# A change to a kernel

A Trainium2 kernel in Tile. Each change is traced through the code before it is run; then its result is given, and at the end why.

## The inputs

From the reference program:

~~~python
D_MODEL = 1024
BATCH = 1
SEQ = 256
DEPTH = 2
HEAD_DIM = 64
A_HEADS = 8
A_KV_HEADS = 2
B_GROUPS = ((128, 1), (512, 4), (2048, 16))
B_HEADS_PER_GROUP = 4
B_HEADS = len(B_GROUPS) * B_HEADS_PER_GROUP
GRID_W = 64
ROPE_THETA = 10000.0
Q_BLOCK = 128
N_EXPERTS = 16
N_GROUPS = 4
EXPERTS_PER_GROUP = N_EXPERTS // N_GROUPS
TOP_K = 2
D_EXPERT = 256
LN_EPS = 1e-5
RMS_EPS = 1e-6
DN_ALPHA = (2.0 * DEPTH) ** 0.25
DN_BETA = (8.0 * DEPTH) ** -0.25
A_Q = A_HEADS * HEAD_DIM
A_KV = A_KV_HEADS * HEAD_DIM
B_W = B_HEADS * HEAD_DIM
B_OUT = B_HEADS_PER_GROUP * HEAD_DIM
N_IN = A_Q + 2 * A_KV + 3 * B_W + 2 * D_MODEL
IN_SPLITS = (A_Q, A_Q + A_KV, A_Q + 2 * A_KV, A_Q + 2 * A_KV + B_W,
             A_Q + 2 * A_KV + 2 * B_W, A_Q + 2 * A_KV + 3 * B_W)
N_MEM = 256
N_BRANCH = 4
BRANCH_WIDTH = D_MODEL // N_BRANCH
IN_WIDTH = 9 * BRANCH_WIDTH
RET_HEADS = BRANCH_WIDTH // HEAD_DIM
RET_CHUNK = 128
POOL_WINDOWS = (2, 4, 8, 16)
POOL_GROUPS = len(POOL_WINDOWS)
def setup_inputs(seed=0):
    out = dict(first_inputs(seed))
    for name, value in second_inputs(seed + 1).items():
        if name != "x":
            out[name + "_2"] = value
    return out
def setup_inputs(seed=0):
    import zlib
    import numpy as np
    out = dict(_drawn_inputs(seed))
    spreads = {}
    factors = {'b_ada': 2.77,
     'q_norm_g': 8.0,
     'k_norm_g': 8.0,
     'norm_mem_g_2': 8.0,
     'ret_norm_g_2': 6.711,
     'pool_scale_2': 4.303,
     'na_q_norm_g_2': 8.0,
     'na_k_norm_g_2': 8.0,
     'na_rpb_2': 64.0,
     'mem_q_norm_g_2': 8.0,
     'mem_k_norm_g_2': 8.0,
     'norm_ffn_g_2': 2.978}
    for name, (base, spread) in spreads.items():
        noise = np.random.default_rng([zlib.crc32(name.encode()), seed]).standard_normal(out[name].shape)
        drawn = base * np.exp(spread * noise) if base else spread * noise
        out[name] = __import__('jax').numpy.asarray(drawn.astype(out[name].dtype))
    for name, factor in factors.items():
        out[name] = (out[name] * factor).astype(out[name].dtype)
    return out
~~~

## The kernel

This version passes the check below. Parts that the changes do not touch are left out, as marked.

~~~python
import math
from contextlib import ExitStack
import numpy as np
import concourse.bass as bass
import concourse.tile as tile
from concourse import mybir
F = mybir.dt.float32
R = mybir.dt.float32r
I32 = mybir.dt.int32
AF = mybir.ActivationFunctionType
OP = mybir.AluOpType
AX = mybir.AxisListType
DEPTH = 2
D = 1024
S = 256
# ... lines 16 to 19 left out
RMS_EPS = 1e-6
SLOPES = [2.0 ** (-8.0 * (h + 1) / 12) for h in range(12)]
TU = ((0, 2, 3, 6), (2, 3, 4, 6))
TJ = ((1, 2, 3), (2,))
NSB = (2, 2)
# ... lines 25 to 32 left out
NB8, NRAW, NHL, NT2, NZ1 = 9, 4, 6, 6, 4
# ... lines 34 to 40 left out
CV_MK = CV_MQ + 2
CV_N = CV_MK + 2
class Block:
    def __init__(self, net, src, nk):
        self.net, self.r, self.nk = net, net.raw(src), nk
        self.parts = [None, None]
    def hi(self, i):
        net = self.net
        h = net.wh.tile([128, 1024], R, name="whi", tag="whi")
        net.nc.scalar.copy(h, self.r[:, i * 1024:(i + 1) * 1024])
        self.parts[i] = h
    def lo(self, i, eng=None):
        net, h = self.net, self.parts[i]
        l = net.wl.tile([128, 1024], R, name="wlo", tag="wlo")
        (eng or net.nc.vector).tensor_sub(l, self.r[:, i * 1024:(i + 1) * 1024], h.bitcast(F))
        self.parts[i] = (h, l)
    def split(self, i):
        self.hi(i)
        self.lo(i)
    def __call__(self, k, cs):
        n = self.nk // 2
        nc_ = 2048 // self.nk
        h, l = self.parts[k // n]
        o = (k % n) * nc_
        sl = slice(o + cs.start, o + cs.stop)
        return h[:, sl], l[:, sl]
class Chain:
    def __init__(self, net, banks, lnr, xo, z, gain=None):
        self.net, self.nc, self.banks, self.lnr, self.xo, self.zo, self.gain = net, net.nc, banks, lnr, xo, z, gain
        self.sm = net.small([128, 4], "ln_sm", 4)
# ... lines 71 to 73 left out
        hs = slice(h * 512, (h + 1) * 512)
# ... lines 75 to 83 left out
        self.nc.scalar.activation(self.xo, self.u, AF.Square, bias=self.nmu, accum_out=self.q)
    def r1(self):
        self.rs = self.net.rstd(self.q, 1, LN_EPS, 1.0 / D)
# ... lines 87 to 99 left out
        self.rs = self.net.rstd(self.mv[:, 1:2], 1, LN_EPS)
    def s1b(self):
        for h in range(2):
            hs = slice(h * 512, (h + 1) * 512)
            self.nc.vector.scalar_tensor_tensor(self.u[:, hs], self.banks[h], self.mv[:, 0:1], self.lnr[:, 0, hs],
                                                op0=OP.subtract, op1=OP.mult)
    def s2(self):
        n = 1 if self.gain is None else 2
        for h in range(n):
            hs = slice(h * 512, D // n + h * 512)
            self.nc.vector.scalar_tensor_tensor(self.xo[:, hs], self.u[:, hs], self.rs, self.lnr[:, 1, hs],
                                                op0=OP.mult, op1=OP.add, accum_out=self.sm[:, 2 + h:3 + h])
    def sq2(self):
        nc = self.nc
        if self.gain is None:
            self.q = self.net.small([128, 1], "ln_q", 4)
            self.nmu = self.net.small([128, 1], "ln_nmu", 4)
            nc.vector.tensor_scalar_mul(self.nmu, self.sm[:, 2:3], -1.0 / D)
            nc.scalar.activation(self.zo, self.xo, AF.Square, bias=self.nmu, accum_out=self.q)
        else:
            self.q = self.net.small([128, 2], "ln_q2", 4)
            for h in range(2):
                hs = slice(h * 512, (h + 1) * 512)
                nc.scalar.activation(self.zo[:, hs], self.xo[:, hs], AF.Square, scale=1.0 / 32,
                                     accum_out=self.q[:, h:h + 1])
    def r2(self):
        if self.gain is None:
            self.rs = self.net.rstd(self.q, 1, LN_EPS, 1.0 / D)
        else:
            self.rs = self.net.rstd(self.q[:, 0:1], 1, RMS_EPS, self.q[:, 1:2], OP.add)
    def z(self):
        for h in range(2):
            hs = slice(h * 512, (h + 1) * 512)
            if self.gain is None:
                self.nc.vector.tensor_scalar(self.zo[:, hs], self.xo[:, hs], self.nmu, self.rs,
                                             op0=OP.add, op1=OP.mult)
            else:
                self.nc.vector.scalar_tensor_tensor(self.zo[:, hs], self.xo[:, hs], self.rs, self.gain[:, hs],
                                                    op0=OP.mult, op1=OP.mult)
class Net:
    def __init__(self, tc, a, out, ctx, dbg=None):
        self.tc, self.nc, self.a, self.out = tc, tc.nc, a, out
        self.dbg_hook = dbg
        self.ctx = ctx
        P = lambda name, bufs, **k: ctx.enter_context(tc.tile_pool(name=name, bufs=bufs, **k))
        self.const = P("const", 1)
        self.big = P("big", NB8)
        self.wr = P("wr", NRAW)
        self.wh = P("wh", NHL)
# ... lines 149 to 155 stand in the diff
        self.sm = P("sm", 1)
        self.ps = P("ps", 1, space=bass.MemoryType.PSUM)
    def b8(self, shape, dt=F, name="b8"):
        return self.big.tile(shape, dt, name=name, tag="b8")
    def t2(self, shape, dt=F, name="t2"):
        return self.sm.tile(shape, dt, name=name, tag="t2", bufs=NT2)
    def small(self, shape, name, bufs=2, dt=F):
        return self.sm.tile(shape, dt, name=name, tag=name, bufs=bufs)
    def acc(self, name="acc"):
        return self.ps.tile([128, 512], F, name=name, tag="acc", bufs=4)
    def tp(self, name="tp"):
        return self.ps.tile([128, 512], F, name=name, tag="tp", bufs=2)
    def sb(self, name="sb"):
        return self.ps.tile([128, 512], F, name=name, tag="sb", bufs=2)
# ... lines 170 to 172 left out
    def raw(self, src):
        r = self.wr.tile([128, 2048], F, name="wraw", tag="wraw")
        self.nc.sync.dma_start(r, src)
        return r
    def wblk(self, src, nk, pool=()):
        b = Block(self, src, nk)
        for i in range(2):
            b.hi(i)
            b.lo(i, self.nc.gpsimd if i in pool else None)
        self.tick()
        return b
    def tick(self):
        if self.bg and self.bg_on:
            self.bg.pop(0)()
    def fill(self, n=1):
        for _ in range(n):
            if self.fills:
                self.fills.pop(0)()
# ... lines 191 to 195 left out
    def mm3(self, ps, l, r, first, last):
        mm = self.nc.tensor.matmul
        mm(ps, l[0], r[0], start=first, stop=False)
        mm(ps, l[0], r[1], start=False, stop=False)
        mm(ps, l[1], r[0], start=False, stop=last)
    def rstd(self, var, n, eps, scale=1.0, op=OP.mult):
# ... lines 202 to 215 left out
    def head_rstd(self, x, nh):
        nc = self.nc
        sq = self.t2([128, 512], name="sq")
        ss = self.small([128, 16], "ssq", 3)
        nc.scalar.activation(sq[:, :nh * 64], x, AF.Square)
        nc.vector.tensor_reduce(ss[:, :nh], sq[:, :nh * 64].rearrange("p (h d) -> p h d", d=64),
                                axis=AX.X, op=OP.add)
        return self.rstd(ss[:, :nh], nh, RMS_EPS, 1.0 / 64)
    def fm_pair(self):
        return self.b8([128, 8, 256], R, name="fm_hi"), self.b8([128, 8, 256], R, name="fm_lo")
    def to_fm(self, z, t, fm, scale=None, shift=None):
        for b in range(2):
            self.fm_put(self.fm_tr(z, b), t, b, fm, scale, shift)
    def fm_tr(self, z, b, ps=None):
# ... lines 230 to 253 left out
        hi, lo = fm
        ts = slice(t * 128, (t + 1) * 128)
# ... lines 256 to 258 left out
    def proj_tm(self, x, specs, nk=8, by_block=False):
        ws = []
        for srcs, ncol in specs:
# ... lines 262 to 264 left out
        banks = []
        for _, ncol in specs:
# ... lines 267 to 288 left out
    def fm_bank(self, x, get, col0, nk, nfeat=2, ps=None):
        ps = ps or self.acc()
        for i in range(nfeat):
            cs = slice(col0 + i * 128, col0 + (i + 1) * 128)
            for k in range(nk):
                self.mm3(ps[:, i * 256:(i + 1) * 256], get(k, cs), (x[0][:, k], x[1][:, k]),
                         k == 0, k == nk - 1)
        return ps
    def exps(self, s, zz, n=2, w=256, inplace=False):
        nc = self.nc
        nm = self.small([128, 4], "sm_nm", 4)
        nc.vector.tensor_reduce(nm[:, :n], s, axis=AX.X, op=OP.max, negate=True)
        p = s if inplace else self.t2([128, n, w], name="prob")
        for i in range(n):
            nc.scalar.activation(p[:, i], s[:, i], AF.Exp, bias=nm[:, i:i + 1], accum_out=zz[i])
        return p
    def share(self, p, rz):
        for i in range(p.shape[1]):
            self.nc.vector.tensor_scalar_mul(p[:, i], p[:, i], rz[:, i:i + 1])
    def p_fm(self, p):
        q = self.tp()
        for t in range(2):
            for c in range(2):
                self.nc.tensor.transpose(q[:, c * 256 + t * 128:c * 256 + (t + 1) * 128],
                                         p[:, t, c * 128:(c + 1) * 128], self.ident)
        pt = self.t2([128, 2, 256], name="pt")
        self.nc.scalar.copy(pt, q.rearrange("p (c q) -> p c q", c=2))
        return pt
    def two_heads(self, o, pts, vs):
        n = len(pts[0])
        for c in range(n):
            for i in range(2):
                self.nc.tensor.matmul(o[i * 64:(i + 1) * 64], vs[i][c], pts[i][c], start=(c == 0), stop=(c == n - 1))
    def split_to(self, hi, lo, ps, scale=None):
        nc = self.nc
        if scale is None:
            nc.scalar.copy(hi, ps)
            nc.vector.tensor_sub(lo, ps, hi.bitcast(F))
        else:
            nc.scalar.activation(hi, ps, AF.Copy, scale=scale)
            nc.vector.scalar_tensor_tensor(lo, ps, scale, hi.bitcast(F), op0=OP.mult, op1=OP.subtract)
    def setup(self):
# ... lines 331 to 333 left out
        self.ident = C([128, 128], "ident")
        self.x = self.b8([128, 2, D], name="x")
        nc.sync.dma_start(self.cv, a["cv"])
        nc.gpsimd.dma_start(self.ident, a["k_ident"])
        self.iota = C([128, 128], "iota")
        self.tril = C([128, 128], "tril", R)
# ... lines 340 to 342 left out
        self.ones_r = C([128, 128], "ones", R)
        nc.vector.memset(self.ones_r.bitcast(F), 1.0)
        self.ones = self.ones_r.bitcast(F)
        self.mhalf = C([128, 16], "mhalf")
        nc.vector.memset(self.mhalf, -0.5)
        self.cond = C([128, 8], "cond")
        nc.scalar.activation(self.cond, self.cv[:, CV_C:CV_C + 8], AF.Silu)
        self.wrt = C([128, 8, NE], "wrt")
        nc.gpsimd.dma_start(self.wrt, self.rows(a["w_router"], 0, 8, 0, NE))
        self.rbias = C([128, NE], "rbias")
        nc.gpsimd.dma_start(self.rbias, bass.AP(tensor=a["router_bias"].tensor, offset=0,
                                                ap=[[0, 128], [1, NE]]))
    def ada_piece(self, l, pc, fin, row=False):
        nc = self.nc
        box = {}
        def load(k):
            if k == 0:
                box["acc"] = self.sm.tile([128, D], F, name="ada_acc", tag="s4b", bufs=2)
                if row:
                    nc.gpsimd.memset(box["acc"], 0.0)
                    nc.gpsimd.dma_start(box["acc"][0:1, :],
# ... lines 364 to 392 stand in the diff
        bc = CV_BADA + 48 * l + 8 * j + f0
        nc.vector.scalar_tensor_tensor(dst[:, f0:f0 + n], ps[:, :n], float(plus), self.cv[:, bc:bc + n],
                                       op0=OP.add, op1=OP.add)
    def ada_row(self, acc, scale):
# ... lines 397 to 403 stand in the diff
    def ada_mod1(self, l):
        self.mod1 = (self.small([128, 8], "sh1", 2), self.small([128, 8], "sc1", 2))
        sh, sc = self.mod1
        def fin(b, acc):
            self.ada_cols(l, acc, sh, 4 * b, 4, 0, 0, 0)
            self.ada_cols(l, acc, sc, 4 * b, 4, 512, 1, 1)
        return [self.ada_piece(l, b, lambda acc, b=b: fin(b, acc)) for b in range(2)]
    def bcast_row(self, dst, src, off, n):
        self.nc.gpsimd.dma_start(dst, bass.AP(tensor=src.tensor, offset=src.offset + off, ap=[[0, 128], [1, n]]))
    def flush(self, left=0):
        self.bg_on = True
        while len(self.bg) > left:
            self.tick()
        if not self.bg:
            self.settle()
    def block1(self, l):
# ... lines 420 to 425 left out
        nxt = self.ada_mod1(l + 1) if l + 1 < DEPTH else []
        self.bg += self.ada_piece(l, 3, lambda acc: self.ada_cols(l, acc, sh2, 0, 8, 0, 3, 0))
        self.bg += self.ada_piece(l, 4, lambda acc: self.ada_cols(l, acc, sc2, 0, 8, 0, 4, 1))
        self.bg += self.ada_piece(l, 2, lambda acc: m2.update(g1=self.ada_row(acc, 0.5)), True)
        self.bg += self.ada_piece(l, 5, lambda acc: m2.update(g2=self.ada_row(acc, 1.0)), True)
        for st in nxt:
            self.bg += st
        self.mixer(l, self.hT)
        mT = self.mem_fm(l)
        lnr = self.b8([128, 2, D], name="lnrow")
        self.bcast_row(lnr[:, 0], a["ln1_g"][l], 0, D)
        self.bcast_row(lnr[:, 1], a["ln1_b"][l], 0, D)
        assert len(self.bg) <= 24 + len(nxt) * 4 - 9
        self.router_mod(sc2, sh2)
        banks = self.tm_out(self.mrg, a["wo"][l], 8)
# ... lines 441 to 445 left out
        self.hT = self.hT2
        self.dbg(f"xf{l}", self.x)
    def tail(self, l, banks, lnr, x, mT, g1, sc2, sh2):
        nc, a = self.nc, self.a
        E = mybir.EngineType
# ... lines 451 to 453 left out
        with self.tc.manual_schedule(engines={E.DVE, E.Activation, E.PE}):
# ... lines 455 to 457 left out
            bk = []
            def mm(half, i, t):
                ts = slice(t * 128, (t + 1) * 128)
                for k in (2 * i, 2 * i + 1):
                    f = 4 * half + k
                    self.mm3(bk[t], (mT[0][:, f, ts], mT[1][:, f, ts]), mem[half](k, slice(0, 512)), f == 0, f == 7)
# ... lines 464 to 606 left out
        hT = self.hT2 = self.fm_pair()
# ... lines 608 to 646 left out
        E = mybir.EngineType
        with self.tc.manual_schedule(engines={E.DVE, E.Activation, E.PE}):
# ... lines 649 to 656 left out
            def load(b):
                for k in range(4):
                    r = self.wr.tile([128, 2048], F, name="wraw", tag="wraw")
                    for i in range(2):
                        nc.sync.dma_start(r[:, i * D:(i + 1) * D], a["ada"][0, b * 4 + k][:, i * D:(i + 1) * D])
                        raws[b].append(r[:, i * D:(i + 1) * D])
            def add(b, acc, f):
                if f == 0:
                    nc.vector.tensor_scalar_mul(acc, raws[b][0], self.cond[:, 0:1])
                else:
                    nc.vector.scalar_tensor_tensor(acc, raws[b][f], self.cond[:, f:f + 1], acc, op0=OP.mult, op1=OP.add)
# ... lines 668 to 768 left out
    def z1(self, t, name):
        return self.sm.tile([128, D], F, name=name, tag="z1", bufs=NZ1)
    def tm_out(self, x, srcs, nk):
        banks = [[self.acc() for _ in range(2)] for _ in range(2)]
        nb = nk // 2
        def go(t, b, get):
            ts = slice(t * 128, (t + 1) * 128)
# ... lines 776 to 781 left out
        for b in range(nb):
# ... lines 783 to 786 left out
            else:
                last.append((b, get))
# ... lines 789 to 791 left out
        return banks
    def rope_tables(self, l):
# ... lines 794 to 797 left out
        rope = self.t2([128, 2, 2, 64], name="rope")
        nc.gpsimd.dma_start(rope, a["k_rope"])
        rt = self.sm.tile([128, 2, 2, 2, 64], F, name="ropeg", tag="grow", bufs=2)
        for i in range(2):
            for t in range(2):
                nc.gpsimd.tensor_mul(rt[:, i, t, 0], rope[:, t, 0], gq[:, i])
                gv = gq[:, i].rearrange("p (d e) -> p d e", e=2)
                sv = rope[:, t, 1].rearrange("p (d e) -> p d e", e=2)
                ov = rt[:, i, t, 1].rearrange("p (d e) -> p d e", e=2)
                for e in range(2):
                    nc.gpsimd.tensor_mul(ov[:, :, e], sv[:, :, e], gv[:, :, 1 - e])
        self.rt = rt
    def mixer(self, l, hT):
        nc, a = self.nc, self.a
        w = a["win"][l]
        rt = self.rt
        self.bg_on = False
        if l == 0:
            qa, kva = self.qkv
        else:
            qa, kva = self.proj_tm(hT, [([self.pre[0], self.pre[1]], 512), ([self.pre[2]], 256)])
        u1, u2, u3 = [self.b8([128, 2048], name="dil") for _ in range(3)]
        qdT = u1[:, 0:1536].rearrange("p (c w) -> p c w", c=6)
        kdT = u2[:, 0:1536].rearrange("p (c w) -> p c w", c=6)
        vd0 = u3[:, 0:1024].rearrange("p (t w) -> p t w", t=2)
        vd1 = u1[:, 1536:2048].rearrange("p (t w) -> p t w", t=2)
        d2 = u2[:, 1536:2048].rearrange("p (t w) -> p t w", t=2)
# ... lines 825 to 881 stand in the diff
                    j = 2 * jj + i
# ... lines 883 to 983 stand in the diff
            for i in range(2):
                ps = self.fm_bank((oa[:, 0], oa[:, 1]), hl, i * 256, 4)
                fs = slice(4 * b + 2 * i, 4 * b + 2 * i + 2)
                nc.vector.scalar_tensor_tensor(mr[:, fs], gt[0][:, fs], 1.0, ps.rearrange("p (f w) -> p f w", f=2),
                                               op0=OP.add, op1=OP.mult)
        mh = self.b8([128, 8, 256], R, name="mrg_hi")
# ... lines 990 to 996 stand in the diff
                                           op0=OP.add, op1=OP.mult)
            nc.vector.tensor_add(m, m, mr[:, fs])
            nc.scalar.copy(mh[:, fs], m)
            nc.vector.tensor_sub(ml[:, fs], m, mh[:, fs].bitcast(F))
        self.mrg = ((lambda f: mh[:, f]), (lambda f: ml[:, f]))
    def router_mod(self, sc2, sh2):
        nc = self.nc
        wr = self.wr2 = self.small([128, 8, NE], "wr2", 1)
        for f in range(8):
            nc.gpsimd.tensor_scalar_mul(wr[:, f], self.wrt[:, f], sc2[:, f:f + 1])
        ps = self.tp()
        for f in range(8):
            nc.tensor.matmul(ps[:, :NE], sh2[:, f:f + 1].to_broadcast([128, 128]), self.wrt[:, f],
# ... lines 1010 to 1012 left out
    def router_in(self, z, zT, t):
        for b in range(2):
            p = self.fm_tr(z[:, t], b)
            self.nc.scalar.copy(zT[:, 4 * b:4 * b + 4, t * 128:(t + 1) * 128], p.rearrange("p (f w) -> p f w", f=4))
# ... lines 1017 to 1020 left out
    def route(self, zT, gap):
        nc = self.nc
        ps = self.rps
        lg = self.small([128, 2, NE], "lg", 1)
        nc.vector.tensor_tensor(lg, ps[:, :2 * NE].rearrange("p (t e) -> p t e", t=2),
                                self.br[:, None, :].to_broadcast([128, 2, NE]), op=OP.add)
# ... lines 1027 to 1029 left out
        pk = self.sb()
        for _ in range(WA):
# ... lines 1032 to 1042 left out
        gs = self.small([128, 2, 4], "gs", 1)
# ... lines 1044 to 1047 left out
        nc.vector.tensor_reduce(gm, gs, axis=AX.X, op=OP.max)
# ... lines 1049 to 1051 left out
        nc.vector.tensor_reduce(gm, eq, axis=AX.X, op=OP.min)
        nc.vector.tensor_tensor(mem, eq, gm[:, :, None].to_broadcast([128, 2, 4]), op=OP.is_equal)
        ps = self.sb()
# ... lines 1055 to 1079 left out
        nc.vector.tensor_reduce(rk, gtt, axis=AX.X, op=OP.add)
# ... lines 1081 to 1093 left out
        self.ov = self.small([128, 1], "ov", 2, I32)
        nc.vector.tensor_scalar(self.ov, mx, 128.5, None, op0=OP.is_gt)
# ... lines 1096 to 1101 left out
        ps = self.tp("gu")
# ... lines 1103 to 1116 left out
        at = self.t2([128, 2, 2, 128], R, name="at")
# ... lines 1118 to 1127 left out
        z, xb, hh, hl, dT, cws = (st[k] for k in ("z", "xb", "hh", "hl", "dT", "cws"))
        pos, cw, ov = self.pos, self.cw, self.ov
# ... lines 1130 to 1134 left out
        banks, y, ys = None, None, {}
# ... lines 1136 to 1144 left out
        at = None
# ... lines 1146 to 1178 left out
        with self.tc.manual_schedule(engines={mybir.EngineType.DVE, mybir.EngineType.Activation}):
# ... lines 1180 to 1186 left out
        vs = []
# ... lines 1188 to 1200 left out
        mm = nc.tensor.matmul
# ... lines 1202 to 1212 left out
        pa, pt, y = self.tp(), self.tp(), [self.sb(), self.sb()]
# ... lines 1214 to 1255 left out
        row = self.small([128, D], "grow", 2)
# ... lines 1257 to 1261 left out
        ss = self.small([128, 1], "rms_ss", 3)
        nc.scalar.activation(z, x, AF.Square, accum_out=ss)
        rs = self.rstd(ss, 1, RMS_EPS, 1.0 / D)
        nc.vector.scalar_tensor_tensor(z, x, rs, grow, op0=OP.mult, op1=OP.mult)
# ... lines 1266 to 1299 left out
    def decay_log(self, l):
        nc = self.nc
        x = self.small([128, 8], "dec_x", 1)
        for i, nm in enumerate(("ret_decay_fwd_2", "ret_decay_bwd_2")):
            self.bcast_row(x[:, 4 * i:4 * i + 4], self.a[nm][l], 0, 4)
        u = self.small([128, 8], "dec_u", 1)
        s = self.small([128, 8], "dec_s", 1)
        q = self.small([128, 8], "dec_q", 1)
        p = self.small([128, 8], "dec_p", 1)
        nc.vector.scalar_tensor_tensor(u, x, -1.0, x, op0=OP.mult, op1=OP.min)
        nc.scalar.activation(u, u, AF.Exp)
        nc.vector.tensor_scalar_add(s, u, 2.0)
        nc.vector.reciprocal(s, s)
        nc.vector.tensor_mul(s, s, u)
        nc.vector.tensor_mul(q, s, s)
        nc.vector.memset(p, 2.0 / 17)
        for n in (15, 13, 11, 9, 7, 5, 3, 1):
            nc.vector.tensor_mul(p, p, q)
            nc.vector.tensor_scalar_add(p, p, 2.0 / n)
        nc.vector.tensor_mul(p, p, s)
        lg = self.dlog = self.small([128, 8], "dec_l", 2)
        nc.vector.scalar_tensor_tensor(lg, x, 0.0, p, op0=OP.min, op1=OP.subtract)
# ... lines 1322 to 1341 left out
        for i, (dst, gain) in enumerate(outs):
# ... lines 1343 to 1350 left out
        zz = self.small([128, 2, 8], "att_z", 2)
# ... lines 1352 to 1426 left out
        bk, banks = self.proj_tm(hT, [([p[0], p[1]], 512), ([p[2], w[3]], 512)])
# ... lines 1428 to 1460 left out
        bg, = self.proj_tm(hT, [([w[4]], 256)])
# ... lines 1462 to 1527 left out
        bk, bk2 = self.proj_tm(hT, [([w[5], w[6]], 512), ([w[7], w[8]], 512)])
# ... lines 1529 to 1545 left out
        banks = self.tm_out(((lambda f: mh[:, f]), (lambda f: ml[:, f])), a["wo2"][l], 8)
# ... lines 1547 to 1553 left out
        hT = self.fm_pair()
# ... lines 1555 to 1590 left out
        banks = self.tm_out(((lambda f: ah[f // 8][:, f % 8]), (lambda f: al[f // 8][:, f % 8])),
                            a["ffo"][l], 22)
# ... lines 1593 to 1603 left out
        self.ctx.enter_context(self.tc.manual_schedule(engines={mybir.EngineType.Pool, mybir.EngineType.SP}))
# ... lines 1605 to 1612 left out
        for blk in (self.block1, self.block2):
# ... lines 1614 to 1620 left out
    row, col = (p // 64).astype(f), (p % 64).astype(f)
# ... lines 1622 to 1624 left out
    cc = np.repeat(co, 2, -1)
    ss = np.stack([-si, si], -1).reshape(S, 64)
    tok = lambda t: np.ascontiguousarray(t.reshape(2, 128, *t.shape[1:]).swapaxes(0, 1), dtype=f)
    rope = tok(np.stack([cc, ss], 1))
# ... lines 1629 to 1637 left out
    dist = tok(np.stack(ds, 1))
# ... lines 1639 to 1643 left out
        lo, hi = np.clip(p - h, 0, S), np.clip(p + h, 0, S)
# ... lines 1645 to 1687 left out
        sc = [[(i * 512, i * 512 + 512), (D + i * 512, D + i * 512 + 512)] for i in range(2)]
# ... lines 1689 to 1728 left out
~~~

## The check

Each version is built for the chip and then run in the instruction-level simulator with its race detector on. The run must end, and the outputs must be finite and agree with the reference within bounds. A version can fail by a data race, a semaphore race, a deadlock, NaN or inf, wrong values, a read of memory that it has not written, or a refusal by the build. The simulator fills memory that was never written with NaN and refuses most reads of bytes that still belong to an earlier tile. Tile gives a tile its slot at its first write; tiles of one tag take their slots in the order in which the code first writes them, while other ready work may be reordered; a deadlock over slots is found when the kernel is built. The race detector takes semaphore waits and drains, with what follows from them, as order. Queue order serves between TensorE's matmuls and transposes, except in the row-tile case below; on another engine it does not order a compute instruction's write after an earlier compute instruction's read, whatever the distance. It also counts as data races, when nothing orders them, two engines on one PSUM bank and 32-partition quadrant, reads included; two matmuls from different row tiles of one tiling mode into one bank and quadrant; and two Pool instructions in which different Q7 cores both read or both write the same 16 partitions, the cores being counted from each operand's start partition. A wait on an engine's compute instruction covers its earlier compute instructions. Most reads of SBUF or PSUM bytes last written under another tensor's name are refused, padding included.

## Change 1, to the kernel above

~~~diff
--- before.py
+++ after.py
@@ -149,7 +149,9 @@
         self.wl = P("wl", NHL)
         self.bg = []
         self.fills = []
-        self.pend = None
+        self.pend = []
+        self.late = []
+        self.defer = False
         self.bg_on = True
         self.dr = P("dr", 1, space=bass.MemoryType.DRAM)
         self.mkv = {}
@@ -364,29 +366,38 @@
                                         bass.AP(tensor=self.a["b_ada"].tensor, offset=l * 6 * D + pc * D,
                                                 ap=[[D, 1], [1, D]]))
             return self.raw(self.a["ada"][l, pc * 4 + k])
-        def add(k, r):
+        def add(f, r):
             acc = box["acc"]
-            for i in range(2):
-                f = 2 * k + i
-                rv = r[:, i * D:(i + 1) * D]
-                if f == 0 and not row:
-                    nc.vector.tensor_scalar_mul(acc, rv, self.cond[:, 0:1])
-                else:
-                    nc.vector.scalar_tensor_tensor(acc, rv, self.cond[:, f:f + 1], acc, op0=OP.mult, op1=OP.add)
-            if k == 3:
-                fin(acc)
+            rv = r[:, f % 2 * D:(f % 2 + 1) * D]
+            if f == 0 and not row:
+                nc.vector.tensor_scalar_mul(acc, rv, self.cond[:, 0:1])
+            else:
+                nc.vector.scalar_tensor_tensor(acc, rv, self.cond[:, f:f + 1], acc, op0=OP.mult, op1=OP.add)
+            if f == 7:
+                self.late.append(lambda: fin(acc))
+                if not self.defer:
+                    self.sums()
         def go(k):
+            self.sums()
             r = load(k)
             self.settle()
-            self.pend = lambda: add(k, r)
+            self.pend = [lambda i=i: add(2 * k + i, r) for i in range(2)]
         return [lambda k=k: go(k) for k in range(4)]
     def settle(self):
-        if self.pend:
-            self.pend()
-            self.pend = None
+        while self.pend:
+            self.pend.pop(0)()
+    def sums(self):
+        while self.late:
+            self.late.pop(0)()
+    def tick2(self):
+        if not self.bg:
+            return [], []
+        old, self.pend = self.pend, []
+        self.bg.pop(0)()
+        return old[:1], old[1:]
     def ada_cols(self, l, acc, dst, f0, n, off, j, plus):
         nc = self.nc
-        ps = self.sb()
+        ps = self.acc() if self.defer else self.sb()
         for f in range(n):
             nc.tensor.matmul(ps[:, f:f + 1], acc[:, off + f * 128:off + (f + 1) * 128],
                              self.ones[:, 0:1], start=True, stop=True)
@@ -397,7 +408,7 @@
         nc = self.nc
         row = self.small([128, D], "grow", 2)
         for h in range(2):
-            ps = self.tp()
+            ps = self.acc() if self.defer else self.tp()
             nc.tensor.matmul(ps, self.ones, acc[:, h * 512:(h + 1) * 512], start=True, stop=True)
             nc.scalar.activation(row[:, h * 512:(h + 1) * 512], ps, AF.Copy, scale=float(scale))
         return row
@@ -825,57 +836,83 @@
         d01 = u3[:, 1024:2048].rearrange("p (t g w) -> p t g w", t=2, g=2)
         dist = [[d01[:, t, 0], d01[:, t, 1], d2[:, t]] for t in range(2)]
         gt = [self.b8([128, 8, 256], name="gate") for _ in range(2)]
-        def fm_job(i, dst, func, scale, ps=None):
-            hl = self.wblk(w[i], 8)
-            ps = self.fm_bank(hT, hl, 0, 8, ps=ps and ps())
-            nc.scalar.activation(dst, ps, func, scale=scale)
-        def vd_job(dst, n, srcs):
-            bk, = self.proj_tm(hT, [(srcs, n)])
-            for t in range(2):
-                nc.scalar.copy(dst[:, t], bk[t])
-        for dst, i0, sc in ((qdT, 3, 0.125), (kdT, 6, 1.0)):
-            for b in range(3):
-                self.fills.append(lambda i=i0 + b, d=dst[:, 2 * b:2 * b + 2], sc=sc:
-                                  fm_job(i, d, AF.Copy, sc, self.sb if i < 3 + NSB[l] else None))
-        self.fills.append(lambda: vd_job(vd0, 512, [w[9], w[10]]))
-        self.fills.append(lambda: vd_job(vd1, 256, [w[11]]))
-        self.fill(2)
         va = self.small([128, 2, 128], "va", 1)
+        oa = self.b8([128, 2, 4, 256], R, name="oa")
+        box = {}
+        def load(n):
+            if n < 17:
+                blk[n] = Block(self, w[3 + n], 4 if n in (6, 7) else 8)
+        def bank(n):
+            if n not in banks:
+                banks[n] = self.sb() if n < 2 else self.acc()
+            return banks[n]
+        def mm(n, i):
+            o, h = i // 2, i % 2
+            if n in (6, 7):
+                ts = slice(o * 128, (o + 1) * 128)
+                ps = bank(6 + o * 100)
+                for k in (2 * h, 2 * h + 1):
+                    f = 4 * (n - 6) + k
+                    self.mm3(ps, (hT[0][:, f, ts], hT[1][:, f, ts]), blk[n](k, slice(0, 512)), f == 0, f == 7)
+                return
+            ps = bank(n)[:, o * 256:(o + 1) * 256]
+            for k in range(4 * h, 4 * h + 4):
+                if n == 8:
+                    ts = slice(o * 128, (o + 1) * 128)
+                    self.mm3(ps, (hT[0][:, k, ts], hT[1][:, k, ts]), blk[n](k, slice(0, 256)), k == 0, k == 7)
+                else:
+                    self.mm3(ps, blk[n](k, slice(o * 128, (o + 1) * 128)), (hT[0][:, k], hT[1][:, k]), k == 0, k == 7)
+        def ev(n):
+            if n == 6:
+                return
+            if n == 7:
+                for t in range(2):
+                    nc.scalar.copy(vd0[:, t], banks[6 + t * 100])
+                return
+            if n < 6:
+                dst = (qdT, kdT)[n // 3][:, n % 3 * 2:n % 3 * 2 + 2]
+                nc.scalar.activation(dst, banks[n], AF.Copy, scale=0.125 if n < 3 else 1.0)
+            elif n == 8:
+                nc.scalar.copy(vd1, banks[n].rearrange("p (t w) -> p t w", t=2))
+            else:
+                b = (n - 9) % 4
+                nc.scalar.activation(gt[(n - 9) // 4][:, 2 * b:2 * b + 2], banks[n], AF.Tanh, scale=0.5)
+        blk, banks = {}, {}
+        def hi(n, i):
+            if n < 17:
+                blk[n].hi(i)
+        def lo(n, i):
+            if n < 17:
+                blk[n].lo(i)
+        def do(pieces):
+            for f in pieces:
+                f()
         qaT = self.sm.tile([128, 4, 256], F, name="qaT", tag="grow", bufs=2)
         kaT = self.sm.tile([128, 256], F, name="kaT", tag="kaT", bufs=1)
-        qrs = []
-        krs = []
-        for t in range(2):
-            nc.scalar.copy(va[:, t], kva[t][:, 128:256])
-            for which, src, nh in ((0, qa[t][:, :512], 8), (1, kva[t][:, :128], 2)):
-                rs = self.head_rstd(src, nh)
-                if which == 0:
-                    v = self.small([128, 16], "rs8", 2)
-                    nc.vector.tensor_scalar_mul(v[:, :nh], rs, 0.125)
-                    rs = v[:, :nh]
-                A = self.t2([128, nh, 64], name="ropeA")
-                B = self.t2([128, nh, 32, 2], name="ropeB")
-                s3 = src.rearrange("p (h d) -> p h d", d=64)
-                s4 = src.rearrange("p (h d e) -> p h d e", d=32, e=2)
-                cc = rt[:, which, t, 0][:, None, :].to_broadcast([128, nh, 64])
-                nc.vector.tensor_mul(A, s3, cc)
-                sv = rt[:, which, t, 1].rearrange("p (d e) -> p d e", e=2)
-                for e in range(2):
-                    nc.vector.tensor_mul(B[:, :, :, e], s4[:, :, :, 1 - e],
-                                         sv[:, None, :, e].to_broadcast([128, nh, 32]))
-                nc.vector.tensor_add(A, A, B.rearrange("p h d e -> p h (d e)"))
+        qrs, krs = [None] * 2, [None] * 2
+        def rope(t, which):
+            src, nh = ((qa[t][:, :512], 8), (kva[t][:, :128], 2))[which]
+            A = self.t2([128, nh, 64], name="ropeA")
+            B = self.t2([128, nh, 32, 2], name="ropeB")
+            s3 = src.rearrange("p (h d) -> p h d", d=64)
+            s4 = src.rearrange("p (h d e) -> p h d e", d=32, e=2)
+            nc.vector.tensor_mul(A, s3, rt[:, which, t, 0][:, None, :].to_broadcast([128, nh, 64]))
+            sv = rt[:, which, t, 1].rearrange("p (d e) -> p d e", e=2)
+            for e in range(2):
+                nc.vector.tensor_mul(B[:, :, :, e], s4[:, :, :, 1 - e],
+                                     sv[:, None, :, e].to_broadcast([128, nh, 32]))
+            B = B.rearrange("p h d e -> p h (d e)")
+            if which:
+                nc.vector.tensor_add(A, A, B)
+                krs[t] = A
+            else:
                 o = self.t2([128, 512], name="roped")
-                rb = rs[:, :, None].to_broadcast([128, nh, 64])
-                if which == 0:
-                    for s in range(2):
-                        ov = o.rearrange("p (j s d) -> p j s d", j=4, s=2)[:, :, s]
-                        nc.vector.tensor_mul(ov, A[:, s * 4:(s + 1) * 4],
-                                             rs[:, s * 4:(s + 1) * 4, None].to_broadcast([128, 4, 64]))
-                    qrs.append(o)
-                else:
-                    nc.vector.tensor_mul(o[:, :128].rearrange("p (h d) -> p h d", d=64), A, rb)
-                    krs.append(o)
-        for jj in range(2):
+                nc.vector.tensor_add(o.rearrange("p (j s d) -> p s j d", j=4, s=2),
+                                     A.rearrange("p (s j) d -> p s j d", s=2), B.rearrange("p (s j) d -> p s j d", s=2))
+                qrs[t] = o
+        def k_norm(t):
+            nc.vector.tensor_mul(krs[t], krs[t], rsk[t][:, :, None].to_broadcast([128, 2, 64]))
+        def q_tr(jj):
             p = self.tp()
             for i in range(2):
                 for t in range(2):
@@ -883,101 +920,260 @@
                     nc.tensor.transpose(p[:, i * 256 + t * 128:i * 256 + (t + 1) * 128],
                                         qrs[t][:, j * 128:(j + 1) * 128], self.ident)
             nc.scalar.copy(qaT[:, 2 * jj:2 * jj + 2], p)
-        p = self.tp()
-        for t in range(2):
-            nc.tensor.transpose(p[:, t * 128:(t + 1) * 128], krs[t][:, :128], self.ident)
-        nc.scalar.copy(kaT, p[:, :256])
-        oa = self.b8([128, 2, 4, 256], R, name="oa")
+        def k_tr():
+            p = self.tp()
+            for t in range(2):
+                nc.tensor.transpose(p[:, t * 128:(t + 1) * 128], krs[t].rearrange("p h d -> p (h d)"), self.ident)
+            nc.scalar.copy(kaT, p[:, :256])
         zz = self.small([128, 2, 8], "att_z", 2)
-        def scores(j):
-            pr = []
+        def S(j):
+            ss = box["s", j] = [self.sb() for _ in range(2)]
+            for t in range(2):
+                for h in range(2):
+                    hs = slice(h * 64, (h + 1) * 64)
+                    nc.tensor.matmul(ss[h][:, t * 256:(t + 1) * 256], qaT[hs, j, t * 128:(t + 1) * 128], kaT[hs, :],
+                                     start=True, stop=True)
+        def X(j):
+            pr = box["p", j] = []
             for h in range(2):
-                s = self.sb()
-                hs = slice(h * 64, (h + 1) * 64)
+                s3 = box["s", j][h].rearrange("p (n w) -> p n w", n=2)
+                n = 4 * h + j
+                nm = self.small([128, 4], "sm_nm", 4)
+                nc.vector.tensor_reduce(nm[:, :2], s3, axis=AX.X, op=OP.max, negate=True)
+                nc.vector.tensor_tensor(nm[:, :2], nm[:, :2], rsq[:, :, n], op=OP.mult)
+                p = self.t2([128, 2, 256], name="prob")
                 for t in range(2):
-                    nc.tensor.matmul(s[:, t * 256:(t + 1) * 256], qaT[hs, j, t * 128:(t + 1) * 128], kaT[hs, :],
-                                     start=True, stop=True)
-                n = 2 * j + h
-                pr.append(self.exps(s.rearrange("p (n w) -> p n w", n=2), [zz[:, t, n:n + 1] for t in range(2)]))
-            return pr
-        def values(j, pr):
+                    nc.scalar.activation(p[:, t], s3[:, t], AF.Exp, bias=nm[:, t:t + 1], scale=rsq[:, t, n:n + 1],
+                                         accum_out=zz[:, t, n:n + 1])
+                pr.append(p)
+        def N(j):
+            pr = box["p", j]
             rz = self.small([128, 2, 2], "att_rz", 2)
-            nc.vector.reciprocal(rz, zz[:, :, 2 * j:2 * j + 2])
-            pts = []
+            nc.vector.reciprocal(rz, zz[:, :, j:j + 5:4])
+            self.share(pr[0], rz[:, :, 0])
+            for t in range(2):
+                nc.scalar.activation(pr[1][:, t], pr[1][:, t], AF.Copy, scale=rz[:, t, 1:2])
+        def T(j):
+            pr = box["p", j]
             for h in range(2):
-                self.share(pr[h], rz[:, :, h])
-                pts.append(self.p_fm(pr[h]))
+                q = self.tp()
+                for c in range(2):
+                    for t in range(2):
+                        nc.tensor.transpose(q[:, c * 256 + t * 128:c * 256 + (t + 1) * 128],
+                                            pr[h][:, t, c * 128:(c + 1) * 128], self.ident)
+                nc.scalar.copy(pr[h], q.rearrange("p (c q) -> p c q", c=2))
+        def V(j):
             if j % 2 == 0:
-                bank["o"] = self.acc("oacc")
-            o = bank["o"][:, j % 2 * 256:(j % 2 + 1) * 256]
-            self.two_heads(o, [[pt[:, c] for c in range(2)] for pt in pts],
+                box["o"] = self.acc("oacc")
+            o = box["o"][:, j % 2 * 256:(j % 2 + 1) * 256]
+            self.two_heads(o, [[p[:, c] for c in range(2)] for p in box["p", j]],
                            [[va[:, c, h * 64:(h + 1) * 64] for c in range(2)] for h in range(2)])
             self.split_to(oa[:, 0, j], oa[:, 1, j], o)
-        bank = {}
+        zd = self.small([128, 2, 8], "att_z", 2)
+        def DS(u, gs):
+            jp, t = u // 2, u % 2
+            if gs[0] == 0:
+                box["d", u] = [self.sm.tile([128, 3, 256], F, name="sbias", tag="z1", bufs=NZ1) for _ in range(2)]
+            sb = box["d", u]
+            ss = [self.sb() for _ in range(2)]
+            for g in gs:
+                for i in range(2):
+                    hs = slice(i * 64, (i + 1) * 64)
+                    nc.tensor.matmul(ss[i][:, g % 2 * 256:(g % 2 + 1) * 256],
+                                     qdT[hs, 2 * g + jp, t * 128:(t + 1) * 128], kdT[hs, 2 * g + jp, :],
+                                     start=True, stop=True)
+            for g in gs:
+                for i in range(2):
+                    nc.vector.scalar_tensor_tensor(sb[i][:, g], dist[t][g], -SLOPES[4 * g + 2 * jp + i],
+                                                   ss[i][:, g % 2 * 256:(g % 2 + 1) * 256], op0=OP.mult, op1=OP.add)
+        def DX(u, i):
+            sv = box["d", u][i].rearrange("p g w -> p (g w)")[:, None, :]
+            z = zd[:, u % 2, 2 * (u // 2) + i:2 * (u // 2) + i + 1]
+            self.exps(sv, [z], 1, 768, True)
+        def DN(u):
+            c = 2 * (u // 2)
+            rz = self.small([128, 2], "att_rzd", 2)
+            nc.vector.reciprocal(rz, zd[:, u % 2, c:c + 2])
+            for i in range(2):
+                sv = box["d", u][i].rearrange("p g w -> p (g w)")
+                nc.scalar.activation(sv, sv, AF.Copy, scale=rz[:, i:i + 1])
+        def DT(u):
+            for g0, n in ((0, 2), (2, 1)):
+                for i in range(2):
+                    sb = box["d", u][i]
+                    p = self.tp()
+                    for g in range(g0, g0 + n):
+                        for c in range(2):
+                            nc.tensor.transpose(p[:, (2 * (g - g0) + c) * 128:(2 * (g - g0) + c + 1) * 128],
+                                                sb[:, g, c * 128:(c + 1) * 128], self.ident)
+                    nc.scalar.copy(sb[:, g0:g0 + n], p[:, :n * 256].rearrange("p (g w) -> p g w", g=n))
+        def DV(u):
+            jp, t = u // 2, u % 2
+            if u == 0:
+                box["od"] = self.acc("obacc")
+                box["ob"] = [self.t2([128, 2, 256], R, name="ob") for _ in range(2)]
+            od, ob = box["od"], box["ob"]
+            vs = [[], []]
+            for i in range(2):
+                for g in range(3):
+                    h = 4 * g + 2 * jp + i
+                    vs[i] += [vd0[:, c, h * 64:(h + 1) * 64] if h < 8 else vd1[:, c, (h - 8) * 64:(h - 7) * 64]
+                              for c in range(2)]
+            self.two_heads(od[:, jp * 256 + t * 128:jp * 256 + (t + 1) * 128],
+                           [[pt[:, g, c * 128:(c + 1) * 128] for g in range(3) for c in range(2)]
+                            for pt in box["d", u]], vs)
+            if t:
+                self.split_to(ob[0][:, jp], ob[1][:, jp], od[:, jp * 256:(jp + 1) * 256])
+        E = mybir.EngineType
+        self.defer = True
+        with self.tc.manual_schedule(engines={E.DVE, E.Activation, E.PE}):
+            load(0)
+            load(1)
+            hi(0, 0)
+            lo(0, 0)
+            hi(0, 1)
+            for t in range(2):
+                nc.scalar.copy(va[:, t], kva[t][:, 128:256])
+            rsk = [self.head_rstd(kva[t][:, :128], 2) for t in range(2)]
+            lo(0, 1)
+            for t in range(2):
+                rope(t, 1)
+            for i in range(4):
+                mm(0, i)
+            ev(0)
+            load(2)
+            rope(0, 0)
+            hi(1, 0)
+            lo(1, 0)
+            for t in range(2):
+                k_norm(t)
+            rope(1, 0)
+            k_tr()
+            hi(1, 1)
+            lo(1, 1)
+            rsq = self.small([128, 2, 8], "rsq", 1)
+            for t in range(2):
+                sq = self.t2([128, 512], name="sq")
+                nc.scalar.activation(sq, qa[t][:, :512], AF.Square)
+                ss = self.small([128, 16], "ssq", 3)
+                nc.vector.tensor_reduce(ss[:, :8], sq.rearrange("p (h d) -> p h d", d=64), axis=AX.X, op=OP.add)
+                v = self.small([128, 16], "rs_v", 3)
+                nc.vector.tensor_scalar_add(v[:, :8], ss[:, :8], 64 * RMS_EPS)
+                nc.gpsimd.tensor_tensor(rsq[:, t], v[:, :8], self.mhalf[:, :8], op=OP.pow)
+            for i in range(2):
+                mm(1, i)
+            q_tr(0)
+            mm(1, 2)
+            q_tr(1)
+            mm(1, 3)
+            ev(1)
+            load(3)
+            hi(2, 0)
+            lo(2, 0)
+            hi(2, 1)
+            lo(2, 1)
+            S(0)
+            X(0)
+            for i in range(4):
+                mm(2, i)
+            ev(2)
+            hi(3, 0)
+            lo(3, 0)
+            N(0)
+            hi(3, 1)
+            lo(3, 1)
+            nc.gpsimd.dma_start(d01, a["k_dist"][:, :, 0:2])
+            nc.gpsimd.dma_start(d2, a["k_dist"][:, :, 2])
+            for j in range(4):
+                n = 3 + j
+                load(n + 1)
+                t0, t1 = self.tick2()
+                if j < 3:
+                    S(j + 1)
+                    hi(n + 1, 0)
+                    X(j + 1)
+                else:
+                    DS(0, (0, 1))
+                    hi(n + 1, 0)
+                T(j)
+                mm(n, 0)
+                lo(n + 1, 0)
+                do(t0)
+                hi(n + 1, 1)
+                V(j)
+                mm(n, 1)
+                if j < 3:
+                    N(j + 1)
+                else:
+                    DS(0, (2,))
+                    DX(0, 0)
+                    DX(0, 1)
+                lo(n + 1, 1)
+                do(t1)
+                for i in (2, 3):
+                    mm(n, i)
+                ev(n)
+            if l == DEPTH - 1:
+                self.decay_log(0)
+            DN(0)
+            for n in (7, 8):
+                load(n + 1)
+                t0, t1 = self.tick2()
+                hi(n + 1, 0)
+                lo(n + 1, 0)
+                for i in range(2):
+                    mm(n, i)
+                do(t0)
+                hi(n + 1, 1)
+                lo(n + 1, 1)
+                for i in (2, 3):
+                    mm(n, i)
+                do(t1)
+                ev(n)
+            for u in range(4):
+                n = 9 + 2 * u
+                load(n + 1)
+                t0, t1 = self.tick2()
+                if u < 3:
+                    DS(u + 1, (0, 1))
+                hi(n + 1, 0)
+                DT(u)
+                lo(n + 1, 0)
+                do(t0)
+                mm(n, 0)
+                mm(n, 1)
+                hi(n + 1, 1)
+                if u < 3:
+                    DS(u + 1, (2,))
+                DV(u)
+                lo(n + 1, 1)
+                if u < 3:
+                    DX(u + 1, 0)
+                    DX(u + 1, 1)
+                do(t1)
+                mm(n, 2)
+                mm(n, 3)
+                ev(n)
+                n += 1
+                load(n + 1)
+                t0, t1 = self.tick2()
+                hi(n + 1, 0)
+                lo(n + 1, 0)
+                mm(n, 0)
+                mm(n, 1)
+                if u < 3:
+                    DN(u + 1)
+                do(t0)
+                hi(n + 1, 1)
+                lo(n + 1, 1)
+                do(t1)
+                mm(n, 2)
+                mm(n, 3)
+                ev(n)
+            self.sums()
+        self.defer = False
         self.bg_on = True
-        for j in range(4):
-            pr = scores(j)
-            if j == 1:
-                nc.gpsimd.dma_start(d01, a["k_dist"][:, :, 0:2])
-                nc.gpsimd.dma_start(d2, a["k_dist"][:, :, 2])
-            if j in TJ[l]:
-                self.tick()
-            self.fill()
-            values(j, pr)
-        if l == DEPTH - 1:
-            self.decay_log(0)
-        self.fill(len(self.fills))
-        for i in range(2):
-            for b in range(4):
-                self.fills.append(lambda i=i, b=b: fm_job(12 + 4 * i + b, gt[i][:, 2 * b:2 * b + 2], AF.Tanh, 0.5))
-        ob = self.sm.tile([128, 2, 2, 256], R, name="ob", tag="s4b", bufs=2)
-        zz = self.small([128, 2, 8], "att_z", 2)
-        od = self.acc("obacc")
-        for jp in range(2):
-            for t in range(2):
-                sb = [self.sm.tile([128, 3, 256], F, name="sbias", tag="z1", bufs=NZ1) for _ in range(2)]
-                for gs in ((0, 1), (2,)):
-                    ss = [self.sb() for _ in range(2)]
-                    for g in gs:
-                        for i in range(2):
-                            hs = slice(i * 64, (i + 1) * 64)
-                            nc.tensor.matmul(ss[i][:, g % 2 * 256:(g % 2 + 1) * 256],
-                                             qdT[hs, 2 * g + jp, t * 128:(t + 1) * 128], kdT[hs, 2 * g + jp, :],
-                                             start=True, stop=True)
-                    for g in gs:
-                        for i in range(2):
-                            nc.vector.scalar_tensor_tensor(sb[i][:, g], dist[t][g], -SLOPES[4 * g + 2 * jp + i],
-                                                           ss[i][:, g % 2 * 256:(g % 2 + 1) * 256],
-                                                           op0=OP.mult, op1=OP.add)
-                rz = self.small([128, 2], "att_rz", 2)
-                pts = []
-                for i in range(2):
-                    sv = sb[i].rearrange("p g w -> p (g w)")[:, None, :]
-                    self.exps(sv, [zz[:, t, 2 * jp + i:2 * jp + i + 1]], 1, 768, True)
-                    if 2 * (2 * jp + t) + i in TU[l]:
-                        self.tick()
-                    self.fill()
-                    nc.vector.reciprocal(rz[:, i:i + 1], zz[:, t, 2 * jp + i:2 * jp + i + 1])
-                    self.share(sv, rz[:, i:i + 1])
-                for i in range(2):
-                    pt = self.sm.tile([128, 3, 256], F, name="ptd", tag="z1", bufs=NZ1)
-                    for g0, n in ((0, 2), (2, 1)):
-                        p = self.tp()
-                        for g in range(g0, g0 + n):
-                            for c in range(2):
-                                nc.tensor.transpose(p[:, (2 * (g - g0) + c) * 128:(2 * (g - g0) + c + 1) * 128],
-                                                    sb[i][:, g, c * 128:(c + 1) * 128], self.ident)
-                        nc.scalar.copy(pt[:, g0:g0 + n], p[:, :n * 256].rearrange("p (g w) -> p g w", g=n))
-                    pts.append(pt)
-                vs = [[], []]
-                for i in range(2):
-                    for g in range(3):
-                        h = 4 * g + 2 * jp + i
-                        vs[i] += [vd0[:, c, h * 64:(h + 1) * 64] if h < 8 else vd1[:, c, (h - 8) * 64:(h - 7) * 64]
-                                  for c in range(2)]
-                self.two_heads(od[:, jp * 256 + t * 128:jp * 256 + (t + 1) * 128],
-                               [[pt[:, g, c * 128:(c + 1) * 128] for g in range(3) for c in range(2)] for pt in pts], vs)
-            self.split_to(ob[:, 0, jp], ob[:, 1, jp], od[:, jp * 256:(jp + 1) * 256])
+        ob = box["ob"]
         mr = self.b8([128, 8, 256], name="mr")
         for b in range(2):
             hl = self.wblk(a["wa"][l, b], 4)
@@ -990,7 +1186,7 @@
         ml = self.b8([128, 8, 256], R, name="mrg_lo")
         hl = self.wblk(a["wb"][l, 0], 2)
         for b in range(4):
-            ps = self.fm_bank((ob[:, 0], ob[:, 1]), hl, b * 256, 2)
+            ps = self.fm_bank((ob[0], ob[1]), hl, b * 256, 2)
             fs = slice(2 * b, 2 * b + 2)
             m = self.t2([128, 2, 256], name="m2")
             nc.vector.scalar_tensor_tensor(m, gt[1][:, fs], 1.0, ps.rearrange("p (f w) -> p f w", f=2),
~~~

### Trace

1. Hunks in order.
   - `__init__`: `pend` becomes a list; `late` and `defer` are new.
   - `ada_piece`: each raw gives two separate adds; `fin` moves to `late`. Tags s4b and wraw.
   - `settle`, `sums`, `tick2`: new queue handling.
   - `ada_cols`, `ada_row`: take an `acc` bank instead of `sb`/`tp` while deferred.
   - Mixer setup: `fills` jobs become `load`/`hi`/`lo`/`mm`/`ev` over n = 0..16, tags wraw, whi, wlo, banks sb and acc.
   - Rope: K is normalized after rotation, Q is left unnormalized. Tag t2.
   - Attention A: `S`, `X`, `N`, `T`, `V`, with `rsq` inside the exponential and transposes written back into `prob`.
   - Attention B: `DS`, `DX`, `DN`, `DT`, `DV`, in place in `sbias` (z1).
   - One manual schedule on DVE, Activation and PE.
   - `ob` moves from one s4b tile to two t2 tiles; the `wb` call follows.

2. Does an ada sum lose or reorder an add? `old, self.pend = self.pend, []` empties the list before `go`, so its `settle()` does nothing. `t0` and `t1` then run the two old adds. With an empty list at the start, trips 0..3 load piece 3 and its f = 6, 7 run in trip 4. `late` then holds `fin`, and trip 5's `self.sums()` runs it. Every `fin` follows f = 7. With `bg` empty, `tick2` leaves `pend` for `settle`, and the trailing `self.sums()` empties `late`.

3. s4b has two slots. Piece 2 (a row piece) does its memset in trip 8; it needs the slot of piece 3, whose `fin` was written in trip 5. Piece 5 starts in trip 12, after piece 4's `fin` in trip 9. `ob` no longer takes a slot. No cycle. Trips total 4 + 2 + 8 = 14, so `sc2` and `sh2` (complete by trip 9) exist before `router_mod`.

4. Block indices: `w[3 + n]` gives Q 3..5, K 6..8, V 9, 10, 11 and gates 12..19, the old set. `load(17)` and `hi(17)` are guarded. For n = 6, 7, nk is 4, so `k // 2` selects the part and `f = 4 * (n - 6) + k` runs 0..7 across two blocks, starting at 0 and stopping at 7. For the others, o = 0 finishes before o = 1 sets `start`, so clearing the bank's bits harms no open sum.

5. Are the acc banks enough? `qa` and `kva` may hold all four. Bank 2 is first written by `mm(2, 0)`, after every read of `qa`/`kva` in the code. Middle trip j = 3: bank 6, `oacc`, bank 106 are three, leaving one. Both V banks are evacuated at `ev(7)`. From u = 0: `obacc`, one projection bank, and up to two short ada banks make four. A second ada bank waits only for an evacuation written earlier.

6. sb has two. Banks 0 and 1 are evacuated before `S(0)`. `S(j + 1)` follows `X(j)`, and `DS(0, (0, 1))` follows `X(3)`. The `(2,)` pair waits on the DVE adds of the `(0, 1)` pair, written before it. Row tiles h = 0 and h = 1 write `ss[0]` and `ss[1]`, different banks. tp serves only the transposes here, each followed by a copy.

7. t2 has six slots. At `rope(1, 0)`: two `krs`, `qrs[0]`, A, B and the new `roped` make six. The earlier A and B end at the add into `qrs[0]`. Would a fixed rotation deadlock? `qrs[0]` would then fall on the live `krs[0]`, but the scheduler allocates from a free pool, so it takes a released one. The squares for `rsq` can use A's and B's slots. Later at most four `prob` are live (`X(j + 1)` before `V(j)`); then two `ob`, 2 KiB each, the size of the slot. Closed.

8. z1 has four. `DS(1)` makes four live with unit 0. `DS(2)` comes after `DV(0)`. The first trip and last trip (u = 3 adds none) fit, since the old separate `ptd` tiles are gone.

9. wraw has four. `load(0..3)` fill them, `load(4)` needs raw 0, released by `lo(0, 1)`, and ada raw 0 needs raw 1, released by `lo(1, 1)`. In steady state there are block n + 1, the current ada raw and the previous one: three. whi and wlo hold block n and n + 1, four of six.

10. b8: x, two hT, three dil, two gates and oa make nine, as `NB8`. First writes come u1, then u3 and u2 by the dist DMAs. None of them waits for another of the nine.

11. Does each read find its data? `DS(0, (0, 1))` reads `kdT` parts from n = 3, 4, evicted in trips 0 and 1. `DS(0, (2,))` reads n = 5, evicted at the end of trip 2. `d01` and `d2` are loaded before the loop. `DV(0)` reads `vd0` and `vd1`, after `ev(7)` and `ev(8)`. `N(0)` precedes `T(0)`; `DN(0)` precedes `DT(0)`.

12. Mathematics of A. `rsq` = (sum + 64·eps)^-0.5, which equals 0.125·(mean + eps)^-0.5, the former `rs` times 0.125. It is positive, so the negated maximum times `rsq` is the right bias for `scale=rsq`. The packing `p (j s d) -> p s j d` sets slot (j, s) to head 4s + j, and `n = 4 * h + j` reads that head. K's per-head factor commutes with rotation, as `rt` holds the gain. `zz[:, :, j:j + 5:4]` at j = 3 gives 3 and 7, inside 8.

13. In-place transposes: in `T` all four transposes of `pr[h]` come before its copy. In `DT` a group's transposes read only `g0..g0+n-1`, and its copy rewrites those same groups. Tile's dependency tracking orders PE reads before ACT writes. `DV` then reads g and c in the written layout. `zd` columns (t, 2jp + i) match between `DX` and `DN`.

14. Operands: the rope add has three free dims (2, 4, 64). The Trainium skill describes a tensor_tensor layout with three 3-D patterns, and partitions come separately from dim 0, so it fits. `pow` on Pool reads SBUF only, from partition 0. Scale and bias pointers together are legal on ACT by the skill's ScalarE page.

15. grow: `rt`, `qaT`, then `g1`. `g1` is written by the sums of trip 13, after all reads of `rt` and `qaT`. `g2` takes the remaining slot later. The body of `rstd` is left out; two of its results (`rsk`) now live together, and its tag depth cannot be seen. `rs_v` may share a tag there, also unseen. The use of `pend` in the tail is also unseen; truth tests on a list still work.

16. Nothing printed fails. The riskiest new access is the sixth t2 tile in `rope(1, 0)`, closed by the add into `qrs[0]` that releases the earlier A and B. The acc count at j = 3 is next. Should something fail, a slot deadlock is the likeliest form. The forecast is a pass.

Verdict before the run: it passes the check (chance of passing: 75 in 100).

### Result

The version passed the check. It also gave the right result on a Trainium2 chip.

## Why change 1 passed

A near version deadlocked:

~~~text
DeadlockException: Deadlock detected!
Tile wraw_1597 (needed by I-1598, InstDMACopy from kernel.py::177) is waiting for a slot of tag 'wraw' (without tag= or offset=, a tile's tag is its name) of pool 'wr' (bufs=4); all of that tag's slots are held by wraw_1394, wraw_1460, wraw_1465, wraw_1585.
Tile ob_1345 (needed by I-1549, InstTensorCopy from kernel.py::327) is waiting for a slot of tag 's4b' of pool 'sm' (bufs=2); all of that tag's slots are held by ada_acc_1157, ada_acc_1462.
If the tiles on a line above must be live at the same time, raise bufs= for their tag or give some of them another tag.
  line 1921, in kernel: with tile.TileContext(nc) as tc, ExitStack() as ctx:
~~~

From that version to this one:

~~~diff
--- before.py
+++ after.py
@@ -1012,5 +1012,5 @@
             if u == 0:
                 box["od"] = self.acc("obacc")
-                box["ob"] = self.sm.tile([128, 2, 2, 256], R, name="ob", tag="s4b", bufs=2)
+                box["ob"] = [self.t2([128, 2, 256], R, name="ob") for _ in range(2)]
             od, ob = box["od"], box["ob"]
             vs = [[], []]
@@ -1024,5 +1024,5 @@
                             for pt in box["d", u]], vs)
             if t:
-                self.split_to(ob[:, 0, jp], ob[:, 1, jp], od[:, jp * 256:(jp + 1) * 256])
+                self.split_to(ob[0][:, jp], ob[1][:, jp], od[:, jp * 256:(jp + 1) * 256])
         E = mybir.EngineType
         self.defer = True
@@ -1187,5 +1187,5 @@
         hl = self.wblk(a["wb"][l, 0], 2)
         for b in range(4):
-            ps = self.fm_bank((ob[:, 0], ob[:, 1]), hl, b * 256, 2)
+            ps = self.fm_bank((ob[0], ob[1]), hl, b * 256, 2)
             fs = slice(2 * b, 2 * b + 2)
             m = self.t2([128, 2, 256], name="m2")
~~~

The tightest place is the `s4b` tag, with two slots. In the trip that holds `DV(1)` (trip 8, from 0), `tick2` starts piece 2, whose memset takes piece 3's old slot. Piece 4 still holds the other slot: its f = 7 add runs in `do(t1)`, after `DV(1)`, and its `fin` waits for `self.sums()` in trip 9.

In the near version `ob` was also an `s4b` tile, first written by `split_to` in `DV(1)`. The message shows `ob_1345` waiting at I-1549, a TensorCopy (likely `nc.scalar.copy(hi, ps)`), with both slots held by `ada_acc_1157` and `ada_acc_1462` (likely pieces 4 and 2). Inside `manual_schedule` DVE, Activation and PE follow the written order. The DVE subtraction in `split_to` needs that copy, and piece 4's last add stands behind it, so the slot cannot be freed. The `wraw_1597` wait is likely the same stall seen from the weight loads.

Here `box["ob"] = [self.t2([128, 2, 256], R, name="ob") for _ in range(2)]` takes two of six `t2` slots. At most four `prob` tiles were live before, and all are released by `V(3)`. Each half is 2 KiB. The rule, from the message and the code: in a manually ordered section, a first write must not need a slot whose release stands behind that write, by data or by an engine's written order.

The trace in hindsight. Step 3 decided it: it followed pieces 3, 4 and 2 through the two `s4b` slots and noted that `ob` takes none. It did not work out that `ob` in that tag would close a cycle at `DV(1)`; step 16 named the sixth `t2` tile and then the acc count as the riskiest places instead. Step 7 placed the two `ob` tiles in `t2`.



The pass settles the doubts of step 15 for this kernel: the depth of the `rstd` tag, the `rs_v` name and the tail's use of `pend`. Those rested on left-out lines. Step 9 also could not see which `wraw` tiles the earlier tail leaves held; the build found no deadlock.

To carry over. When background sums are interleaved into a manually ordered section, list for each first write of a shared tag which tiles hold its slots, and check that their last uses are written earlier; give a long-lived tile such as `ob` a tag with spare slots.
